# A change to a kernel

A Trainium2 kernel in Tile. Each change is traced through the code before it is run; then its result is given, and at the end why.

## The inputs

From the reference program:

~~~python
D_MODEL = 1024
BATCH = 1
SEQ = 512
DEPTH = 2
D_FF = 2816
N_SUB = 3
W_A = D_MODEL // 2
W_B = D_MODEL // 2
H_A = 8
DH_A = W_A // H_A
G_B = 8
DG_B = W_B // G_B
CONV_A = 4
CONV_B = 31
LRU_C = 8.0
W_C = D_MODEL
H_C = 8
DH_C = W_C // H_C
CHUNK = 128
EPS = 1e-6
kernel_name = "hybrid_rglru_conformer_gmlp_block"
_first_inputs = setup_inputs
_narrow_inputs = setup_inputs
~~~

The reference program's inputs, by name, type and shape:

~~~text
x: float32 [1, 512, 1024]
c: float32 [1, 1024]
ada_w: float32 [2, 1024, 9216]
ada_b: float32 [2, 9216]
norm_pre: float32 [2, 3, 1024]
norm_post: float32 [2, 3, 1024]
ffn_w13: float32 [2, 2, 1024, 5632]
ffn_w2: float32 [2, 2, 2816, 1024]
ab_w_in: float32 [1, 1024, 2048]
a_conv_w: float32 [1, 4, 512]
a_conv_b: float32 [1, 512]
a_gate_w: float32 [1, 8, 64, 128]
a_gate_b: float32 [1, 8, 128]
a_lam: float32 [1, 512]
b_conv_w: float32 [1, 31, 512]
b_conv_b: float32 [1, 512]
b_norm_g: float32 [1, 512]
b_norm_b: float32 [1, 512]
ab_w_out: float32 [1, 1024, 1024]
c_w_in: float32 [1, 1024, 2048]
c_b_in: float32 [1, 2048]
c_norm_g: float32 [1, 1024]
c_norm_b: float32 [1, 1024]
c_w_s: float32 [1, 8, 128, 128]
c_b_s: float32 [1, 8, 128]
c_w_out: float32 [1, 1024, 1024]
~~~

## The kernel

This version passes the check below.

~~~python
from contextlib import ExitStack
import concourse.bass as bass
import concourse.tile as tile
from concourse import mybir
from concourse._compat import with_exitstack
F32 = mybir.dt.float32
F32R = mybir.dt.float32r
I32 = mybir.dt.int32
AF = mybir.ActivationFunctionType
ALU = mybir.AluOpType
ADD, SUB, MUL, MAX, MIN = ALU.add, ALU.subtract, ALU.mult, ALU.max, ALU.min
P = 128
D = 1024
T = 512
KT = D // P
DFF = 2816
CHUNKS = ((0, 7), (7, 14), (14, 22))
NPAIR = 22
EPS = 1e-6
NTAIL = 6
AT1 = (0, 1, 5)
AT2 = (0, 2, 6)
HALVES = ((0, 256), (256, 512))
_VEC = [
    ("ada_b", 144), ("pre", 48), ("post", 48), ("acw", 16), ("acb", 4), ("lam", 4), ("gbr", 4), ("gbi", 4),
    ("bcw", 124), ("bcb", 4), ("bng", 4), ("bnb", 4), ("cbu", 8), ("cng", 8), ("cnb", 8),
]
_OFF = {}
_n = 0
for _name, _w in _VEC:
    _OFF[_name] = (_n, _w)
    _n += _w
NVEC = _n
@with_exitstack
def trunk_kernel(ctx: ExitStack, tc: tile.TileContext, a: dict, out: bass.AP):
    nc = tc.nc
    V, S, PE, G = nc.vector, nc.scalar, nc.tensor, nc.gpsimd
    ctx.enter_context(tc.manual_schedule(engines={nc.tensor.engine}))
    cst = ctx.enter_context(tc.tile_pool(name="cst", bufs=1))
    sb = ctx.enter_context(tc.tile_pool(name="sb", bufs=1))
    ps = ctx.enter_context(tc.tile_pool(name="ps", bufs=1, space=bass.MemoryType.PSUM))
    uid = [0]
    def nm(base):
        uid[0] += 1
        return f"{base}_{uid[0]}"
    def t_tmp(w=T):
        return sb.tile([P, w], F32, tag="tmp", bufs=7, name=nm("tmp"))
    def t_small(w):
        return sb.tile([P, w], F32, tag=f"small{w}", bufs=4, name=nm("sm"))
    def t_hid(dt=F32):
        return sb.tile([P, T], dt, tag="hid", bufs=17, name=nm("hid"))
    def t_y():
        return sb.tile([P, T], F32, tag="y", bufs=8, name=nm("y"))
    def t_raw():
        return sb.tile([P, 1024], F32, tag="raw", bufs=4, name=nm("raw"))
    def t_mm(shape=(P, T)):
        return ps.tile(list(shape), F32, tag="mm", bufs=6, name=nm("mm"))
    def t_st():
        return ps.tile([P, T], F32, tag="st", bufs=2, name=nm("st"))
    cb = cst.tile([P, D], F32, name="cb")
    nc.sync.dma_start(cb, a["c"].partition_broadcast(P))
    vec = cst.tile([P, NVEC], F32, name="vec")
    nc.sync.dma_start(vec, a["vec"])
    def vc(name, i=0, w=None):
        o, n = _OFF[name]
        return vec[:, o + i : o + i + (n - i if w is None else w)]
    ones = cst.tile([P, P], F32, name="ones")
    V.memset(ones, 1.0)
    ident = cst.tile([P, P], F32, name="ident")
    G.affine_select(
        out=ident, in_=ones, pattern=[[-1, P]], compare_op=ALU.is_equal, fill=0.0, base=0, channel_multiplier=1
    )
    th0 = t_raw()
    S.activation(th0, cb, AF.Tanh, scale=0.5)
    V.scalar_tensor_tensor(cb, th0, 1.0, cb, op0=ADD, op1=MUL)
    V.tensor_scalar(cb, cb, 0.5, None, op0=MUL)
    modc = cst.tile([P, 144], F32, name="modc")
    drv = cst.tile([P, 144], F32, name="drv")
    def dcol(ph, typ, f, w=1):
        o = ph * 24 + typ * 8 + f
        return drv[:, o : o + w]
    def ada_block(ph, typ, f):
        i = ph * 24 + typ * 8 + f
        w = t_raw()
        nc.sync.dma_start(w, a["ada_w"][i])
        V.scalar_tensor_tensor(w, w, 1.0, cb, op0=MUL, op1=MUL, accum_out=modc[:, i : i + 1])
    def ada_fin(ph, typ, f, w):
        i = ph * 24 + typ * 8 + f
        m = modc[:, i : i + w]
        d = dcol(ph, typ, f, w)
        n = ph * 8 + f
        if typ == 0:
            V.tensor_tensor(d, m, vc("ada_b", i, w), op=ADD)
            return
        V.tensor_tensor(m, m, vc("ada_b", i, w), op=ADD)
        V.scalar_tensor_tensor(d, m, 1.0, vc("pre" if typ == 1 else "post", n, w), op0=ADD, op1=MUL)
        if typ == 2 and ph % 3 != 1:
            V.tensor_scalar(d, d, 0.5, None, op0=MUL)
    def ada_jobs(ph, typs):
        jobs = []
        for typ in typs:
            for f in range(KT):
                def job(typ=typ, f=f):
                    ada_block(ph, typ, f)
                    if f == KT - 1:
                        ada_fin(ph, typ, 0, KT)
                jobs.append(job)
        return jobs
    bg = []
    def run_bg(n=1):
        for _ in range(n):
            if bg:
                bg.pop(0)()
    def load_w(src, cols):
        raw = t_raw()
        nc.sync.dma_start(raw[:, :cols], src)
        wh = sb.tile([P, 1024], F32R, tag="wh", bufs=8, name=nm("wh"))
        wl = sb.tile([P, 1024], F32R, tag="wl", bufs=8, name=nm("wl"))
        S.activation(wh[:, :cols], raw[:, :cols], AF.Copy)
        V.tensor_tensor(wl[:, :cols], raw[:, :cols], wh[:, :cols].bitcast(F32), op=SUB)
        return wh, wl
    def split(hi, lo, src, scale=None):
        if scale is None:
            S.activation(hi, src, AF.Copy)
            V.tensor_tensor(lo, src, hi.bitcast(F32), op=SUB)
        else:
            S.activation(hi, src, AF.Copy, scale=scale)
            V.scalar_tensor_tensor(lo, src, scale, hi.bitcast(F32), op0=MUL, op1=SUB)
    def mm3(o, w, c0, hi, lo, start, stop, shared=False):
        wh, wl = w[0][:, c0 : c0 + P], w[1][:, c0 : c0 + P]
        PE.matmul(o, lhsT=wl, rhs=hi, start=start, stop=False, skip_group_check=shared)
        PE.matmul(o, lhsT=wh, rhs=hi, start=False, stop=False, skip_group_check=shared)
        PE.matmul(o, lhsT=wh, rhs=lo, start=False, stop=stop, skip_group_check=shared)
    def rsqrt(y, v):
        w = v.shape[1]
        V.tensor_single_scalar(y.bitcast(I32), v.bitcast(I32), 1, op=ALU.logical_shift_right)
        V.tensor_scalar(y.bitcast(I32), y.bitcast(I32), -1.0, float(0x5F3759DF), op0=MUL, op1=ADD)
        V.tensor_scalar(v, v, -0.5, None, op0=MUL)
        q = t_small(w)
        for _ in range(3):
            V.tensor_tensor(q, y, y, op=MUL)
            V.tensor_tensor(q, q, v, op=MUL)
            V.scalar_tensor_tensor(y, q, 1.5, y, op0=ADD, op1=MUL)
    def rms_stat(acc, w):
        n = w // P
        st = t_st()
        for i in range(n):
            PE.matmul(st[:, i : i + 1], lhsT=acc[:, i * P : (i + 1) * P], rhs=ones[:, 0:1], start=True, stop=True)
        v = t_small(n)
        V.tensor_scalar(v, st[:, :n], 1.0 / D, EPS, op0=MUL, op1=ADD)
        y = t_small(n)
        rsqrt(y, v)
        return y
    def rms_bcast(y):
        n = y.shape[1]
        bc = t_st()
        for i in range(n):
            PE.matmul(
                bc[:, i * P : (i + 1) * P], lhsT=y[:, i : i + 1].to_broadcast([P, P]), rhs=ident, start=True, stop=True
            )
        return bc[:, : n * P]
    xs = [cst.tile([P, T], F32, name=f"x{f}") for f in range(KT)]
    hh = [cst.tile([P, T], F32R, name=f"hh{f}") for f in range(KT)]
    hl = [cst.tile([P, T], F32R, name=f"hl{f}") for f in range(KT)]
    for f in range(KT):
        nc.sync.dma_start(xs[f], a["x"][f])
    class SumSq:
        def __init__(self, w):
            self.w = w
            self.acc = None
        def add(self, src):
            if self.acc is None:
                self.acc = sb.tile([P, self.w], F32, tag="acc", bufs=2, name=nm("acc"))
                S.activation(self.acc, src, AF.Square)
                return
            t = t_tmp(self.w)
            S.activation(t, src, AF.Square)
            V.tensor_tensor(self.acc, self.acc, t, op=ADD)
    def pre_h(ph, f, bc, lo, hi):
        t = t_tmp(hi - lo)
        V.scalar_tensor_tensor(t, xs[f][:, lo:hi], dcol(ph, 1, f), bc, op0=MUL, op1=MUL)
        S.activation(hh[f][:, lo:hi], t, AF.Identity, bias=dcol(ph, 0, f))
        V.scalar_tensor_tensor(
            hl[f][:, lo:hi], t, dcol(ph, 0, f), hh[f][:, lo:hi].bitcast(F32), op0=ADD, op1=SUB
        )
    def chain(ph, ys, ssq, lo, hi, last):
        y = rms_stat(ssq.acc, hi - lo)
        yield
        bc = rms_bcast(y)
        sq = SumSq(hi - lo)
        for f in range(KT):
            t = t_tmp(hi - lo)
            V.scalar_tensor_tensor(t, ys[f][:, lo:hi], dcol(ph, 2, f), bc, op0=MUL, op1=MUL)
            V.tensor_tensor(xs[f][:, lo:hi], xs[f][:, lo:hi], t, op=ADD)
            if last:
                nc.sync.dma_start(out[f * P : (f + 1) * P, lo:hi], xs[f][:, lo:hi])
            else:
                sq.add(xs[f][:, lo:hi])
        if last:
            return
        yield
        y = rms_stat(sq.acc, hi - lo)
        yield
        bc = rms_bcast(y)
        for f in range(KT):
            pre_h(ph + 1, f, bc, lo, hi)
    def weave(steps, gen, at):
        for n, step in enumerate(steps):
            step()
            for _ in range(at.count(n)):
                next(gen, None)
        for _ in gen:
            pass
    class PairHead:
        def __init__(self, src, evac):
            self.src, self.evac_pair = src, evac
            self.w = {}
            self.banks = {}
        def units(self, ks):
            for k in ks:
                self.w[k] = load_w(self.src[k], 768)
        def alloc(self, lo, hi):
            if hi - lo == T:
                prs = [(t_mm(), t_mm()) for _ in range(3)]
                self.banks[lo] = [(g[:, :], u[:, :]) for g, u in prs]
                return False
            prs = [t_mm((P, 2, 256)) for _ in range(3)]
            self.banks[lo] = [(t[:, 0, :], t[:, 1, :]) for t in prs]
            return True
        def mm_k(self, k, lo, hi, shared):
            for p in range(3):
                for s in range(2):
                    mm3(
                        self.banks[lo][p][s], self.w[k], (2 * p + s) * P, hh[k][:, lo:hi], hl[k][:, lo:hi],
                        start=(k == 0 and not (shared and s == 1)), stop=(k == KT - 1), shared=shared,
                    )
        def mm(self, lo, hi):
            shared = self.alloc(lo, hi)
            return [lambda k=k: self.mm_k(k, lo, hi, shared) for k in range(KT)]
        def evac(self, lo, hi):
            for p in range(3):
                self.evac_pair(p, *self.banks[lo][p], lo, hi)
    class FFN:
        def __init__(self, ph, n):
            self.ph = ph
            self.r, self.w2 = a[f"w13r{n}"], [a[f"w2{c}{n}"] for c in range(3)]
            self.hid = {}
            self.head = PairHead(a[f"w13h{n}"], self.evac)
        def evac(self, j, g, u, lo, hi):
            if j not in self.hid:
                self.hid[j] = (t_hid(F32R), t_hid(F32R))
            h, l = self.hid[j]
            t = t_tmp(hi - lo)
            S.activation(t, g, AF.Tanh, scale=0.5)
            V.scalar_tensor_tensor(t, t, 1.0, g, op0=ADD, op1=MUL)
            V.scalar_tensor_tensor(t, t, 0.5, u, op0=MUL, op1=MUL)
            split(h[:, lo:hi], l[:, lo:hi], t)
        def pair(self, j):
            wg = load_w(self.r[2 * (j - 3)], 1024)
            g = t_mm()
            for k in range(KT):
                mm3(g, wg, k * P, hh[k], hl[k], k == 0, k == KT - 1)
            run_bg()
            wu = load_w(self.r[2 * (j - 3) + 1], 1024)
            u = t_mm()
            for k in range(KT):
                mm3(u, wu, k * P, hh[k], hl[k], k == 0, k == KT - 1)
            self.evac(j, g, u, 0, T)
        def down(self, c, f, w, lo, hi):
            j0, j1 = CHUNKS[c]
            o = t_mm((P, hi - lo))
            for j in range(j0, j1):
                h, l = self.hid[j]
                mm3(o, w, (j - j0) * P, h[:, lo:hi], l[:, lo:hi], j == j0, j == j1 - 1)
            if c == 0:
                S.activation(self.ys[f][:, lo:hi], o, AF.Copy)
            else:
                V.tensor_tensor(self.ys[f][:, lo:hi], self.ys[f][:, lo:hi], o, op=ADD)
        def w2_unit(self, c, f):
            j0, j1 = CHUNKS[c]
            return load_w(self.w2[c][f], (j1 - j0) * P)
        def rest(self):
            self.ys = [t_y() for _ in range(KT)]
            self.ssq = [SumSq(256) for _ in range(2)]
            for c, (j0, j1) in enumerate(CHUNKS):
                for j in range(max(j0, 3), j1):
                    self.pair(j)
                for f in range(KT if c < 2 else KT - NTAIL):
                    w = self.w2_unit(c, f)
                    self.down(c, f, w, 0, T)
                    if f % 3 == 1:
                        run_bg()
                    if c == 2:
                        for i, (lo, hi) in enumerate(HALVES):
                            self.ssq[i].add(self.ys[f][:, lo:hi])
            self.wt = {f: self.w2_unit(2, f) for f in range(KT - NTAIL, KT)}
        def tail(self, i):
            lo, hi = HALVES[i]
            def step(f):
                self.down(2, f, self.wt[f], lo, hi)
                self.ssq[i].add(self.ys[f][:, lo:hi])
            return [lambda f=f: step(f) for f in range(KT - NTAIL, KT)]
    class Proj:
        def rest_proj(self):
            self.ys = [None] * KT
            self.ssq = [SumSq(256) for _ in range(2)]
            for f in range(KT - NTAIL):
                w = load_w(self.wo[f], 1024)
                self.one(f, w, 0, T)
                for i, (lo, hi) in enumerate(HALVES):
                    self.ssq[i].add(self.ys[f][:, lo:hi])
            self.wt = {f: load_w(self.wo[f], 1024) for f in range(KT - NTAIL, KT)}
        def one(self, f, w, lo, hi):
            o = t_mm((P, hi - lo))
            for k in range(KT):
                mm3(o, w, k * P, self.pr[k][0][:, lo:hi], self.pr[k][1][:, lo:hi], k == 0, k == KT - 1)
            if self.ys[f] is None:
                self.ys[f] = t_y()
            S.activation(self.ys[f][:, lo:hi], o, AF.Copy)
        def tail(self, i):
            lo, hi = HALVES[i]
            def step(f):
                self.one(f, self.wt[f], lo, hi)
                self.ssq[i].add(self.ys[f][:, lo:hi])
            return [lambda f=f: step(f) for f in range(KT - NTAIL, KT)]
    def feat(src, w, c0=0):
        o = t_mm()
        for k in range(KT):
            mm3(o, w, c0 + k * P, hh[k], hl[k], k == 0, k == KT - 1)
        return o
    class MixAB(Proj):
        def __init__(self, ph):
            self.ph = ph
            self.wo = a["ab_out"]
            self.v = {}
            self.pr = [None] * KT
            self.head = PairHead(a["ab_h"], self.evac)
        def evac(self, j, val, gate, lo, hi):
            if j not in self.v:
                self.v[j] = t_y()
            t = t_tmp(hi - lo)
            S.activation(t, gate, AF.Tanh, scale=0.5)
            V.scalar_tensor_tensor(self.v[j][:, lo:hi], t, 1.0, val, op0=ADD, op1=MUL)
        def consts(self):
            self.bw = cst.tile([P, 124], F32, name="bw")
            V.tensor_scalar(self.bw, vc("bcw"), 0.5, None, op0=MUL)
            self.hb = cst.tile([P, 4], F32, name="hb")
            V.tensor_scalar(self.hb, vc("bnb"), 0.5, None, op0=MUL)
            self.grp = cst.tile([P, 2], F32, name="grp")
            V.memset(self.grp, 0.0)
            V.memset(self.grp[0:64, 0:1], 1.0 / 64)
            V.memset(self.grp[64:128, 1:2], 1.0 / 64)
            blk = t_tmp(P)
            V.memset(blk, 0.0)
            V.memset(blk[0:64, 0:64], 1.0 / 64)
            V.memset(blk[64:128, 64:128], 1.0 / 64)
            self.cen = cst.tile([P, P], F32, name="cen")
            V.tensor_tensor(self.cen, ident, blk, op=SUB)
            self.decay()
        def decay(self):
            lam = vc("lam")
            k = lambda n: cst.tile([P, 4], F32, name=n)
            x, n, r, e, q, s = k("dx"), k("dn"), k("dr"), k("de"), k("dq"), k("ds")
            it = cst.tile([P, 4], I32, name="di")
            S.activation(x, lam, AF.Abs)
            V.tensor_scalar(x, x, 87.0, None, op0=MIN)
            V.tensor_scalar(n, x, 1.4426950408889634, 12582912.0, op0=MUL, op1=ADD)
            V.tensor_scalar(n, n, 12582912.0, None, op0=SUB)
            V.scalar_tensor_tensor(r, n, -0.693359375, x, op0=MUL, op1=ADD)
            V.scalar_tensor_tensor(r, n, 2.12194440e-4, r, op0=MUL, op1=ADD)
            V.tensor_scalar(r, r, -1.0, None, op0=MUL)
            coef = [1.0 / 5040, 1.0 / 720, 1.0 / 120, 1.0 / 24, 1.0 / 6, 0.5, 1.0, 1.0]
            V.tensor_scalar(e, r, coef[0], coef[1], op0=MUL, op1=ADD)
            for c in coef[2:]:
                V.tensor_tensor(e, e, r, op=MUL)
                V.tensor_scalar(e, e, c, None, op0=ADD)
            V.tensor_scalar(n, n, -1.0, 127.0, op0=MUL, op1=ADD)
            V.tensor_copy(it, n)
            V.tensor_single_scalar(it, it, 23, op=ALU.logical_shift_left)
            V.tensor_tensor(e, e, it.bitcast(F32), op=MUL)
            V.tensor_scalar(s, e, 2.0, None, op0=ADD)
            V.reciprocal(s, s)
            V.tensor_tensor(s, s, e, op=MUL)
            V.tensor_tensor(q, s, s, op=MUL)
            V.tensor_scalar(r, q, 1.0 / 17, 1.0 / 15, op0=MUL, op1=ADD)
            for c in (13, 11, 9, 7, 5, 3, 1):
                V.tensor_tensor(r, r, q, op=MUL)
                V.tensor_scalar(r, r, 1.0 / c, None, op0=ADD)
            V.tensor_tensor(r, r, s, op=MUL)
            V.tensor_scalar(n, lam, -1.0, 0.0, op0=MUL, op1=MAX)
            V.scalar_tensor_tensor(r, r, 2.0, n, op0=MUL, op1=ADD)
            self.chalf = k("dch")
            V.tensor_scalar(self.chalf, r, 4.0, None, op0=MUL)
            self.cneg = k("dcn")
            V.tensor_scalar(self.cneg, r, -8.0, None, op0=MUL)
        def conv31(self, j):
            v = self.v[j]
            o = t_hid()
            w = lambda s: self.bw[:, j * 31 + 30 - s : j * 31 + 31 - s]
            S.activation(o, v, AF.Identity, bias=vc("bcb", j, 1), scale=w(0))
            for s in range(1, 31):
                V.scalar_tensor_tensor(o[:, s:], v[:, : T - s], w(s), o[:, s:], op0=MUL, op1=ADD)
            return o
        def norm_b(self, j, o):
            c = t_mm()
            PE.matmul(c, lhsT=self.cen, rhs=o, start=True, stop=True)
            cs = t_tmp()
            S.activation(cs, c, AF.Copy)
            sq = t_tmp()
            S.activation(sq, c, AF.Square)
            st = t_st()
            for i in range(4):
                PE.matmul(
                    st[:, 2 * i : 2 * i + 2], lhsT=sq[:, i * P : (i + 1) * P], rhs=self.grp, start=True, stop=True
                )
            v8 = t_small(8)
            V.tensor_scalar(v8, st[:, :8], EPS, None, op0=ADD)
            y8 = t_small(8)
            rsqrt(y8, v8)
            ex = t_tmp()
            V.tensor_copy(
                ex.rearrange("p (i c) -> p i c", c=64), y8.unsqueeze(2).to_broadcast([P, 8, 64])
            )
            bc = t_st()
            for i in range(4):
                PE.matmul(
                    bc[:, i * P : (i + 1) * P], lhsT=ex[:, i * P : (i + 1) * P], rhs=ident, start=True, stop=True
                )
            n = t_tmp()
            V.scalar_tensor_tensor(n, cs, vc("bng", j, 1), bc, op0=MUL, op1=MUL)
            t = t_tmp()
            S.activation(t, n, AF.Tanh, bias=self.hb[:, j : j + 1], scale=0.5)
            S.activation(n, n, AF.Identity, bias=vc("bnb", j, 1))
            V.scalar_tensor_tensor(n, t, 1.0, n, op0=ADD, op1=MUL)
            h, l = t_hid(F32R), t_hid(F32R)
            split(h, l, n, scale=0.5)
            self.pr[4 + j] = (h, l)
        def conv4(self, j, o):
            x = t_y()
            w = lambda s: vc("acw", j * 4 + 3 - s, 1)
            V.tensor_scalar(x, o, w(0), vc("acb", j, 1), op0=MUL, op1=ADD)
            for s in range(1, 4):
                V.scalar_tensor_tensor(x[:, s:], o[:, : T - s], w(s), x[:, s:], op0=MUL, op1=ADD)
            return x
        def gates(self, j, x):
            gr, gi = t_mm(), t_mm()
            PE.matmul(gr, lhsT=self.gw[0][:, j * P : (j + 1) * P], rhs=x, start=True, stop=True)
            PE.matmul(gi, lhsT=self.gw[1][:, j * P : (j + 1) * P], rhs=x, start=True, stop=True)
            r, i = t_tmp(), t_tmp()
            S.activation(r, gr, AF.Sigmoid, bias=vc("gbr", j, 1))
            S.activation(i, gi, AF.Sigmoid, bias=vc("gbi", j, 1))
            V.tensor_tensor(x, i, x, op=MUL)
            return r
        def recur(self, j, x, r, ga):
            t = t_tmp()
            S.activation(t, r, AF.Tanh, scale=self.chalf[:, j : j + 1])
            S.activation(r, r, AF.Exp, scale=self.cneg[:, j : j + 1])
            V.scalar_tensor_tensor(t, r, 1.0, t, op0=ADD, op1=MUL)
            V.tensor_scalar(r, t, -1.0, 1.0, op0=MUL, op1=ADD)
            V.scalar_tensor_tensor(t, t, 2.0, t, op0=SUB, op1=MUL)
            V.tensor_scalar(t, t, -1.0, 1e-30, op0=MUL, op1=MAX)
            S.activation(t, t, AF.Sqrt)
            V.tensor_tensor(t, t, x, op=MUL)
            V.tensor_tensor_scan(x, r, t, 0.0, op0=MUL, op1=ADD)
            V.tensor_tensor(x, x, ga, op=MUL)
            h, l = t_hid(F32R), t_hid(F32R)
            split(h, l, x)
            self.pr[j] = (h, l)
        def rest(self):
            self.gw = [t_hid(), t_hid()]
            for i in range(2):
                nc.sync.dma_start(self.gw[i], a["gate_w"][:, i * T : (i + 1) * T])
            wv = load_w(a["ab_r"][0], 1024)
            val = feat(None, wv)
            wg = load_w(a["ab_r"][1], 1024)
            gate = feat(None, wg)
            self.evac(3, val, gate, 0, T)
            x, r, ga = {}, {}, {}
            acc = {}
            for j in range(4):
                o = feat(None, load_w(a["ab_r"][2 + j], 1024))
                x[j] = self.conv4(j, o)
                r[j] = self.gates(j, x[j])
            for j in range(4):
                o = feat(None, load_w(a["ab_r"][6 + j], 1024))
                ga[j] = t_hid()
                S.activation(ga[j], o, AF.Gelu_apprx_tanh)
                self.recur(j, x[j], r[j], ga[j])
            for j in range(4):
                acc[j] = self.conv31(j)
                self.norm_b(j, acc[j])
            self.rest_proj()
    class MixC(Proj):
        def __init__(self, ph):
            self.ph = ph
            self.wo = a["c_out"]
            self.head = self
            self.w = {}
            self.banks = {}
            self.v = {}
            self.pr = [None] * KT
        def units(self, ks):
            for k in ks:
                self.w[k] = load_w(a["c_v"][k], 1024)
        def mm(self, lo, hi):
            toks = range(lo // P, hi // P)
            groups = [[(t, fh) for t in toks for fh in range(2)]]
            if lo:
                groups = [[(t, fh) for t in toks] for fh in range(2)]
            def step(grp, k):
                if k == 0:
                    for g in grp:
                        self.banks[g] = t_mm()
                wh, wl = self.w[k]
                for t, fh in grp:
                    o = self.banks[t, fh]
                    h, l = hh[k][:, t * P : (t + 1) * P], hl[k][:, t * P : (t + 1) * P]
                    c = slice(fh * T, (fh + 1) * T)
                    PE.matmul(o, lhsT=h, rhs=wl[:, c], start=(k == 0), stop=False)
                    PE.matmul(o, lhsT=h, rhs=wh[:, c], start=False, stop=False)
                    PE.matmul(o, lhsT=l, rhs=wh[:, c], start=False, stop=(k == KT - 1))
            return [lambda g=g, k=k: step(g, k) for g in groups for k in range(KT)]
        def consts(self):
            self.bias = t_raw()
            nc.sync.dma_start(self.bias, a["c_bv"].partition_broadcast(P))
        def spatial(self):
            bs = t_raw()
            nc.sync.dma_start(bs, a["c_bs"].partition_broadcast(P))
            self.ws = [t_hid(), t_hid()]
            self.e = [t_hid(), t_hid()]
            for i in range(2):
                raw = t_tmp()
                nc.sync.dma_start(raw, a["c_ws"][:, i * T : (i + 1) * T])
                G.affine_select(
                    out=self.ws[i], in_=raw, pattern=[[0, 4], [1, P]], compare_op=ALU.is_ge, fill=0.0, base=0,
                    channel_multiplier=-1,
                )
                rs = t_st()
                PE.matmul(rs, lhsT=ones, rhs=self.ws[i], start=True, stop=True)
                for h in range(4):
                    c = slice(h * P, (h + 1) * P)
                    V.scalar_tensor_tensor(
                        self.e[i][:, c], rs[:, c], vc("cnb", 4 * i + h, 1), bs[:, i * T + h * P : i * T + (h + 1) * P],
                        op0=MUL, op1=ADD,
                    )
        def evac(self, lo, hi):
            for t in range(lo // P, hi // P):
                stats = t_small(12)
                for fh in range(2):
                    self.v[t, fh] = t_hid()
                    v = self.v[t, fh]
                    V.tensor_tensor(v, self.banks[t, fh], self.bias[:, fh * T : (fh + 1) * T], op=ADD)
                    S.activation(v, v, AF.Gelu_apprx_tanh)
                    V.bn_stats(stats[:, 6 * fh : 6 * fh + 6], v)
                mv = t_small(2)
                V.bn_aggr(mv, stats)
                ve = t_small(1)
                V.tensor_scalar(ve, mv[:, 1:2], EPS, None, op0=ADD)
                y = t_small(1)
                rsqrt(y, ve)
                for fh in range(2):
                    v = self.v[t, fh]
                    V.tensor_scalar(v, v, mv[:, 0:1], y, op0=SUB, op1=MUL)
        def mixed(self, j, u):
            o = t_mm()
            i, c = j // 4, (j % 4) * P
            for t in range(4):
                PE.matmul(
                    o[:, t * P : (t + 1) * P], lhsT=self.v[t, i][:, c : c + P], rhs=self.ws[i][:, c : c + P],
                    start=True, stop=True,
                )
            m = t_tmp()
            V.scalar_tensor_tensor(
                m.rearrange("p (i c) -> p i c", c=P), o.rearrange("p (i c) -> p i c", c=P), vc("cng", j, 1),
                self.e[i][:, c : c + P].unsqueeze(1).to_broadcast([P, 4, P]), op0=MUL, op1=ADD,
            )
            V.tensor_tensor(m, m, u, op=MUL)
            h, l = t_hid(F32R), t_hid(F32R)
            split(h, l, m)
            self.pr[j] = (h, l)
        def rest(self):
            self.spatial()
            u = {}
            for j in range(KT):
                o = feat(None, load_w(a["c_u"][j], 1024))
                u[j] = t_y()
                S.activation(u[j], o, AF.Gelu_apprx_tanh, bias=vc("cbu", j, 1))
                if j >= 1:
                    self.mixed(j - 1, u[j - 1])
            self.mixed(KT - 1, u[KT - 1])
            self.rest_proj()
    phases = [FFN(0, 0), MixAB(1), FFN(2, 1), FFN(3, 2), MixC(4), FFN(5, 3)]
    ssq = SumSq(T)
    for f in range(KT):
        ssq.add(xs[f])
    bc = rms_bcast(rms_stat(ssq.acc, T))
    bcs = t_tmp()
    S.activation(bcs, bc, AF.Copy)
    ph = phases[0]
    ph.head.alloc(0, T)
    for f in range(KT):
        ada_block(0, 1, f)
        ada_fin(0, 1, f, 1)
        ada_block(0, 0, f)
        ada_fin(0, 0, f, 1)
        ph.head.units([f])
        pre_h(0, f, bcs, 0, T)
        ph.head.mm_k(f, 0, T, False)
    ph.head.evac(0, T)
    bg.extend(ada_jobs(0, (2,)))
    for n, ph in enumerate(phases):
        last = n == len(phases) - 1
        if not last:
            bg.extend(ada_jobs(n + 1, (1, 0, 2)))
        ph.rest()
        run_bg(100)
        if not last:
            nxt = phases[n + 1]
            if hasattr(nxt, "consts"):
                nxt.consts()
            nxt.head.units(range(2))
        for step in ph.tail(0):
            step()
        weave(ph.tail(1), chain(n, ph.ys, ph.ssq[0], 0, 256, last), AT1)
        if last:
            for _ in chain(n, ph.ys, ph.ssq[1], 256, 512, last):
                pass
            break
        nxt.head.units(range(2, KT))
        weave(nxt.head.mm(0, 256), chain(n, ph.ys, ph.ssq[1], 256, 512, last), AT2)
        nxt.head.evac(0, 256)
        for step in nxt.head.mm(256, 512):
            step()
        nxt.head.evac(256, 512)
def _lay_out(i):
    import numpy as np
    i = {k: np.asarray(v) for k, v in i.items()}
    col = lambda v: np.ascontiguousarray(v).reshape(-1, P).T
    o = {}
    o["x"] = i["x"][0].T.reshape(KT, P, T)
    o["c"] = i["c"]
    o["ada_w"] = i["ada_w"].transpose(0, 2, 1).reshape(144, P, D)
    gb = i["a_gate_b"][0]
    taps = lambda w: w[0].reshape(w.shape[1], 4, P).transpose(2, 1, 0).reshape(P, -1)
    o["vec"] = np.concatenate(
        [
            col(i["ada_b"]), col(i["norm_pre"]), col(i["norm_post"]), taps(i["a_conv_w"]), col(i["a_conv_b"]),
            col(i["a_lam"]), col(gb[:, :64]), col(gb[:, 64:]), taps(i["b_conv_w"]), col(i["b_conv_b"]),
            col(i["b_norm_g"]), col(i["b_norm_b"]), col(i["c_b_in"][0, :D]), col(i["c_norm_g"]), col(i["c_norm_b"]),
        ],
        axis=1,
    )
    def kmajor(w, tiles):
        k = w.reshape(w.shape[0] // P, P, w.shape[1] // P, P)
        return k[:, :, tiles].reshape(k.shape[0], P, len(tiles) * P)
    def mmajor(w, tiles):
        k = w.reshape(w.shape[0] // P, P, w.shape[1] // P, P)
        return k[:, :, tiles].transpose(2, 1, 0, 3).reshape(len(tiles), P, k.shape[0] * P)
    for n in range(4):
        w13, w2 = i["ffn_w13"][n // 2, n % 2], i["ffn_w2"][n // 2, n % 2]
        o[f"w13h{n}"] = kmajor(w13, [0, 22, 1, 23, 2, 24])
        o[f"w13r{n}"] = mmajor(w13, [t for j in range(3, NPAIR) for t in (j, j + NPAIR)])
        for c, (j0, j1) in enumerate(CHUNKS):
            o[f"w2{c}{n}"] = mmajor(w2[j0 * P : j1 * P], list(range(KT)))
    w = i["ab_w_in"][0]
    o["ab_h"] = kmajor(w, [8, 12, 9, 13, 10, 14])
    o["ab_r"] = mmajor(w, [11, 15, 4, 5, 6, 7, 0, 1, 2, 3])
    o["ab_out"] = mmajor(i["ab_w_out"][0], list(range(KT)))
    gw = np.zeros((P, 8, P), np.float32)
    for h in range(8):
        s = slice((h % 2) * 64, (h % 2) * 64 + 64)
        gw[s, h // 2, s] = i["a_gate_w"][0, h, :, :64]
        gw[s, 4 + h // 2, s] = i["a_gate_w"][0, h, :, 64:]
    o["gate_w"] = gw.reshape(P, 1024)
    w = i["c_w_in"][0]
    o["c_v"] = kmajor(w, list(range(8, 16)))
    o["c_u"] = mmajor(w, list(range(8)))
    o["c_out"] = mmajor(i["c_w_out"][0], list(range(KT)))
    o["c_ws"] = i["c_w_s"][0].transpose(2, 0, 1).reshape(P, 1024)
    o["c_bv"] = i["c_b_in"][:, D:]
    o["c_bs"] = i["c_b_s"].reshape(1, D)
    return {k: np.ascontiguousarray(v) for k, v in o.items()}
def kernel(**inputs):
    import numpy as _np
    import concourse.bacc as _bacc
    import concourse.tile as _tile
    from concourse import mybir as _mybir
    from concourse.bass_utils import run_bass_kernel_spmd as _run
    nc = _bacc.Bacc("TRN2", target_bir_lowering=False, num_devices=1)
    arrays, args = {}, {}
    for name, v in _lay_out(inputs).items():
        arrays[f"in_{name}_dram"] = v
        args[name] = nc.dram_tensor(
            f"in_{name}_dram", v.shape, _mybir.dt.from_np(v.dtype), kind="ExternalInput"
        ).ap()
    out = nc.dram_tensor("out_0_dram", (D, T), F32, kind="ExternalOutput").ap()
    with _tile.TileContext(nc) as tc:
        trunk_kernel(tc, args, out)
    r = _run(nc, [arrays], core_ids=[0])
    return _np.ascontiguousarray(r.results[0]["out_0_dram"].T)[None]
~~~

## The check

Each version is built for the chip and then run in the instruction-level simulator with its race detector on. The run must end, and the outputs must be finite and agree with the reference within bounds. A version can fail by a data race, a semaphore race, a deadlock, NaN or inf, wrong values, a read of memory that it has not written, or a refusal by the build. The simulator fills memory that was never written with NaN and refuses most reads of bytes that still belong to an earlier tile. Tile gives a tile its slot at its first write; tiles of one tag take their slots in the order in which the code first writes them, while other ready work may be reordered; a deadlock over slots is found when the kernel is built.

## Change 1, to the kernel above

~~~diff
--- before.py
+++ after.py
@@ -18,6 +18,11 @@
 NPAIR = 22
 EPS = 1e-6
 NTAIL = 6
+TMP = 4
+TMPH = 7
+NPOOL = 12
+PUMP = 6
+NPART = 3
 AT1 = (0, 1, 5)
 AT2 = (0, 2, 6)
 HALVES = ((0, 256), (256, 512))
@@ -44,9 +49,11 @@
         uid[0] += 1
         return f"{base}_{uid[0]}"
     def t_tmp(w=T):
-        return sb.tile([P, w], F32, tag="tmp", bufs=7, name=nm("tmp"))
+        if w == 256:
+            return sb.tile([P, w], F32, tag="tmph", bufs=TMPH, name=nm("tmph"))
+        return sb.tile([P, w], F32, tag="tmp", bufs=TMP, name=nm("tmp"))
     def t_small(w):
-        return sb.tile([P, w], F32, tag=f"small{w}", bufs=4, name=nm("sm"))
+        return sb.tile([P, w], F32, tag=f"small{w}", bufs=6, name=nm("sm"))
     def t_hid(dt=F32):
         return sb.tile([P, T], dt, tag="hid", bufs=17, name=nm("hid"))
     def t_y():
@@ -131,26 +138,31 @@
         PE.matmul(o, lhsT=wl, rhs=hi, start=start, stop=False, skip_group_check=shared)
         PE.matmul(o, lhsT=wh, rhs=hi, start=False, stop=False, skip_group_check=shared)
         PE.matmul(o, lhsT=wh, rhs=lo, start=False, stop=stop, skip_group_check=shared)
-    def rsqrt(y, v):
-        w = v.shape[1]
-        V.tensor_single_scalar(y.bitcast(I32), v.bitcast(I32), 1, op=ALU.logical_shift_right)
-        V.tensor_scalar(y.bitcast(I32), y.bitcast(I32), -1.0, float(0x5F3759DF), op0=MUL, op1=ADD)
+    def rsqrt(src, scale):
+        w = src.shape[1]
+        v, y, q = t_small(w), t_small(w), t_small(w)
+        V.tensor_scalar(v, src, scale, EPS, op0=MUL, op1=ADD)
+        V.tensor_scalar(y.bitcast(I32), v.bitcast(I32), -0.5, float(0x5F3759DF), op0=MUL, op1=ADD)
         V.tensor_scalar(v, v, -0.5, None, op0=MUL)
-        q = t_small(w)
         for _ in range(3):
-            V.tensor_tensor(q, y, y, op=MUL)
-            V.tensor_tensor(q, q, v, op=MUL)
-            V.scalar_tensor_tensor(y, q, 1.5, y, op0=ADD, op1=MUL)
+            if w <= 2:
+                for i in range(w):
+                    c = slice(i, i + 1)
+                    V.tensor_scalar(q[:, c], y[:, c], y[:, c], v[:, c], op0=MUL, op1=MUL)
+                for i in range(w):
+                    c = slice(i, i + 1)
+                    V.tensor_scalar(y[:, c], q[:, c], 1.5, y[:, c], op0=ADD, op1=MUL)
+            else:
+                V.tensor_tensor(q, y, y, op=MUL)
+                V.tensor_tensor(q, q, v, op=MUL)
+                V.scalar_tensor_tensor(y, q, 1.5, y, op0=ADD, op1=MUL)
+        return y
     def rms_stat(acc, w):
         n = w // P
         st = t_st()
         for i in range(n):
             PE.matmul(st[:, i : i + 1], lhsT=acc[:, i * P : (i + 1) * P], rhs=ones[:, 0:1], start=True, stop=True)
-        v = t_small(n)
-        V.tensor_scalar(v, st[:, :n], 1.0 / D, EPS, op0=MUL, op1=ADD)
-        y = t_small(n)
-        rsqrt(y, v)
-        return y
+        return rsqrt(st[:, :n], 1.0 / D)
     def rms_bcast(y):
         n = y.shape[1]
         bc = t_st()
@@ -170,12 +182,12 @@
             self.acc = None
         def add(self, src):
             if self.acc is None:
-                self.acc = sb.tile([P, self.w], F32, tag="acc", bufs=2, name=nm("acc"))
+                self.acc = t_tmp(T) if self.w == T else sb.tile([P, 256], F32, tag="acc", bufs=4, name=nm("acc"))
                 S.activation(self.acc, src, AF.Square)
                 return
             t = t_tmp(self.w)
             S.activation(t, src, AF.Square)
-            V.tensor_tensor(self.acc, self.acc, t, op=ADD)
+            G.tensor_tensor(self.acc, self.acc, t, op=ADD)
     def pre_h(ph, f, bc, lo, hi):
         t = t_tmp(hi - lo)
         V.scalar_tensor_tensor(t, xs[f][:, lo:hi], dcol(ph, 1, f), bc, op0=MUL, op1=MUL)
@@ -395,45 +407,53 @@
             V.tensor_scalar(self.cneg, r, -8.0, None, op0=MUL)
         def conv31(self, j):
             v = self.v[j]
-            o = t_hid()
             w = lambda s: self.bw[:, j * 31 + 30 - s : j * 31 + 31 - s]
-            S.activation(o, v, AF.Identity, bias=vc("bcb", j, 1), scale=w(0))
-            for s in range(1, 31):
-                V.scalar_tensor_tensor(o[:, s:], v[:, : T - s], w(s), o[:, s:], op0=MUL, op1=ADD)
-            return o
-        def norm_b(self, j, o):
-            c = t_mm()
-            PE.matmul(c, lhsT=self.cen, rhs=o, start=True, stop=True)
+            pool = [s for s in range(31) if s * NPOOL // 31 != (s - 1) * NPOOL // 31]
+            ap, ad = t_hid(), t_mm()
+            S.activation(ap, v, AF.Identity, bias=vc("bcb", j, 1), scale=w(0))
+            V.memset(ad[:, 0:1], 0.0)
+            V.tensor_scalar(ad[:, 1:], v[:, : T - 1], w(1), None, op0=MUL)
+            yield
+            for s in range(2, 31):
+                if s in pool:
+                    p = t_tmp()
+                    S.activation(p[:, s:], v[:, : T - s], AF.Copy, scale=w(s))
+                    G.tensor_tensor(ap[:, s:], ap[:, s:], p[:, s:], op=ADD)
+                else:
+                    V.scalar_tensor_tensor(ad[:, s:], v[:, : T - s], w(s), ad[:, s:], op0=MUL, op1=ADD)
+                    yield
+            V.tensor_tensor(ap, ap, ad, op=ADD)
+            self.cv[j] = ap
+            yield
+        def norm_b(self, j):
+            c = t_st()
+            PE.matmul(c, lhsT=self.cen, rhs=self.cv[j], start=True, stop=True)
             cs = t_tmp()
             S.activation(cs, c, AF.Copy)
             sq = t_tmp()
             S.activation(sq, c, AF.Square)
+            yield
             st = t_st()
             for i in range(4):
                 PE.matmul(
                     st[:, 2 * i : 2 * i + 2], lhsT=sq[:, i * P : (i + 1) * P], rhs=self.grp, start=True, stop=True
                 )
-            v8 = t_small(8)
-            V.tensor_scalar(v8, st[:, :8], EPS, None, op0=ADD)
-            y8 = t_small(8)
-            rsqrt(y8, v8)
+            y8 = rsqrt(st[:, :8], 1.0)
             ex = t_tmp()
-            V.tensor_copy(
-                ex.rearrange("p (i c) -> p i c", c=64), y8.unsqueeze(2).to_broadcast([P, 8, 64])
-            )
+            V.tensor_copy(ex.rearrange("p (i c) -> p i c", c=64), y8.unsqueeze(2).to_broadcast([P, 8, 64]))
+            yield
             bc = t_st()
             for i in range(4):
                 PE.matmul(
                     bc[:, i * P : (i + 1) * P], lhsT=ex[:, i * P : (i + 1) * P], rhs=ident, start=True, stop=True
                 )
-            n = t_tmp()
-            V.scalar_tensor_tensor(n, cs, vc("bng", j, 1), bc, op0=MUL, op1=MUL)
+            V.scalar_tensor_tensor(cs, cs, vc("bng", j, 1), bc, op0=MUL, op1=MUL)
             t = t_tmp()
-            S.activation(t, n, AF.Tanh, bias=self.hb[:, j : j + 1], scale=0.5)
-            S.activation(n, n, AF.Identity, bias=vc("bnb", j, 1))
-            V.scalar_tensor_tensor(n, t, 1.0, n, op0=ADD, op1=MUL)
+            S.activation(t, cs, AF.Tanh, bias=self.hb[:, j : j + 1], scale=0.5)
+            S.activation(cs, cs, AF.Identity, bias=vc("bnb", j, 1))
+            V.scalar_tensor_tensor(cs, t, 1.0, cs, op0=ADD, op1=MUL)
             h, l = t_hid(F32R), t_hid(F32R)
-            split(h, l, n, scale=0.5)
+            split(h, l, cs, scale=0.5)
             self.pr[4 + j] = (h, l)
         def conv4(self, j, o):
             x = t_y()
@@ -470,26 +490,78 @@
             self.gw = [t_hid(), t_hid()]
             for i in range(2):
                 nc.sync.dma_start(self.gw[i], a["gate_w"][:, i * T : (i + 1) * T])
-            wv = load_w(a["ab_r"][0], 1024)
-            val = feat(None, wv)
-            wg = load_w(a["ab_r"][1], 1024)
-            gate = feat(None, wg)
+            x, r = {}, {}
+            self.cv = {}
+            conv = [self.conv31(j) for j in range(4)]
+            norms = []
+            def pump(n):
+                for _ in range(n):
+                    while conv:
+                        if next(conv[0], 0) is None:
+                            break
+                        conv.pop(0)
+                        norms.append(self.norm_b(3 - len(conv)))
+            def nstep(n=1):
+                for _ in range(n):
+                    if norms and next(norms[0], 0) == 0:
+                        norms.pop(0)
+            val = feat(None, load_w(a["ab_r"][0], 1024))
+            pump(PUMP)
+            gate = feat(None, load_w(a["ab_r"][1], 1024))
+            pump(PUMP)
             self.evac(3, val, gate, 0, T)
-            x, r, ga = {}, {}, {}
-            acc = {}
             for j in range(4):
                 o = feat(None, load_w(a["ab_r"][2 + j], 1024))
+                if j:
+                    r[j - 1] = self.gates(j - 1, x[j - 1])
                 x[j] = self.conv4(j, o)
-                r[j] = self.gates(j, x[j])
+                pump(PUMP)
+                nstep()
             for j in range(4):
                 o = feat(None, load_w(a["ab_r"][6 + j], 1024))
-                ga[j] = t_hid()
-                S.activation(ga[j], o, AF.Gelu_apprx_tanh)
-                self.recur(j, x[j], r[j], ga[j])
-            for j in range(4):
-                acc[j] = self.conv31(j)
-                self.norm_b(j, acc[j])
-            self.rest_proj()
+                if j == 0:
+                    r[3] = self.gates(3, x[3])
+                ga = t_hid()
+                S.activation(ga, o, AF.Gelu_apprx_tanh)
+                self.recur(j, x[j], r[j], ga)
+                pump(PUMP)
+                nstep()
+            self.ys = [None] * KT
+            self.ssq = [SumSq(256) for _ in range(2)]
+            self.wt = {f: load_w(self.wo[f], 1024) for f in range(KT)}
+            part = {}
+            for f in range(NPART):
+                part[f] = t_mm()
+                self.acc_k(part[f], f, range(4), 0, T)
+                pump(PUMP)
+                nstep()
+            pump(1000)
+            nstep(100)
+            for f in range(KT - NTAIL):
+                self.acc_k(part[f], f, range(4, KT), 0, T)
+                self.put(f, part[f], 0, T)
+                for i, (lo, hi) in enumerate(HALVES):
+                    self.ssq[i].add(self.ys[f][:, lo:hi])
+            self.part = part
+        def acc_k(self, o, f, ks, lo, hi):
+            for k in ks:
+                mm3(o, self.wt[f], k * P, self.pr[k][0][:, lo:hi], self.pr[k][1][:, lo:hi], k == 0, k == KT - 1)
+        def put(self, f, o, lo, hi):
+            if self.ys[f] is None:
+                self.ys[f] = t_y()
+            S.activation(self.ys[f][:, lo:hi], o, AF.Copy)
+        def tail(self, i):
+            lo, hi = HALVES[i]
+            def step(f):
+                if f in self.part:
+                    o = self.part[f][:, lo:hi]
+                    self.acc_k(o, f, range(4, KT), lo, hi)
+                else:
+                    o = t_mm((P, hi - lo))
+                    self.acc_k(o, f, range(KT), lo, hi)
+                self.put(f, o, lo, hi)
+                self.ssq[i].add(self.ys[f][:, lo:hi])
+            return [lambda f=f: step(f) for f in range(KT - NTAIL, KT)]
     class MixC(Proj):
         def __init__(self, ph):
             self.ph = ph
@@ -554,10 +626,7 @@
                     V.bn_stats(stats[:, 6 * fh : 6 * fh + 6], v)
                 mv = t_small(2)
                 V.bn_aggr(mv, stats)
-                ve = t_small(1)
-                V.tensor_scalar(ve, mv[:, 1:2], EPS, None, op0=ADD)
-                y = t_small(1)
-                rsqrt(y, ve)
+                y = rsqrt(mv[:, 1:2], 1.0)
                 for fh in range(2):
                     v = self.v[t, fh]
                     V.tensor_scalar(v, v, mv[:, 0:1], y, op0=SUB, op1=MUL)
~~~

### Trace

1. Hunks in order.
 - Constants: `TMP = 4`, `TMPH = 7`, `NPOOL = 12`, `PUMP = 6`, `NPART = 3`.
 - `t_tmp`: width 256 goes to tag `tmph` (7 slots); all other widths stay in `tmp`, now 4 slots instead of 7. `small*` goes to 6.
 - `rsqrt(src, scale)`: allocates v, y and q itself and uses per-column pointer scalars for w <= 2.
 - `SumSq`: the wide accumulator comes from `tmp`, the half one from `acc` with 4 slots; the add moves to `G`.
 - `conv31`: a generator with `ap` in `hid`, `ad` in PSUM `mm`, and Pool-side products in `tmp`.
 - `norm_b`: a generator with three sections; `c`, `st`, `bc` in `st`; `cs`, `sq`, `ex`, `t` in `tmp`.
 - `MixAB.rest`, `acc_k`, `put`, `tail`: interleaving through `pump` and `nstep`; partial sums in three `mm` banks.
 - `MixC.evac`: uses the new `rsqrt`.

2. Space. `tmp` plus `tmph` is 4·2048 + 7·1024 = 15360 B against 7·2048 = 14336 B. `acc` is 4·1024 B, against 2 slots of up to 2048 B. The `small` growth is a few hundred bytes. Growth is about 1.4 KiB, so no further sum is formed.

3. Operands. `G.tensor_tensor(ap[:, s:], ap[:, s:], p[:, s:], op=ADD)` and the `SumSq` add touch only SBUF. The Trainium skill's PSUM page forbids GpSimd any PSUM operand, and `ad` is touched by `V` alone. `ad` is written in fp32, a 4-byte dtype, which that page allows. `V.tensor_tensor(ap, ap, ad, op=ADD)` has one PSUM input. Each suspicion closes on these lines.

4. `rsqrt`. Shifting right by one and multiplying by -1 becomes one multiply by -0.5 on the integer value. The difference is half a unit plus fp32 rounding of the seed, and three Newton rounds follow. For w <= 2, `q = y*y*v` and `y = (q+1.5)*y` are unchanged in value. This closes.

5. Conv taps. `pool` contains s=0 (0 against -12//31 = -1), then s=3 (36//31 = 1 against 0), and so on, 12 values in all. s=1 gives 0 and 0, so it is on Vector, matching `V.tensor_scalar(ad[:, 1:], ...)`; column 0 is written by the memset. From 2 to 30 there are 11 Pool taps and 18 Vector taps. Yields per conv are 1 + 18 + 1 = 20; the 21st `next` returns 0, pops, and appends `norm_b(3 - len(conv))`, which is j=0 for the first. Every tap is used once.

6. `pump` in `rest`. The first calls stand after val, after gate, and in j=0..3 of the first loop. Steps reach 6, 12, 18 after j=0. At j=1 the 19th and 20th finish conv 0, the 21st `next` pops it and creates norm 0, and conv 1 starts. `nstep()` directly after runs section one of norm 0. So norm 0's sections fall at j=1 (`cs`, `sq`), j=2 (`ex`) and j=3 (`t`).

7. `mm` slots. In the first loop the live tiles are one `o`, `gr`, `gi` and one `ad`: at most four or so of six. Later three `part` banks and one `ad` are live. No cycle appears here from the counts.

8. `tmp` slots, four of them. `gates` is unchanged: `r, i = t_tmp(), t_tmp()`, width T, tag `tmp`. `r` is returned and kept until `recur(j, ...)` in the second loop. Does the tag still hold everything that must live together? The passing code had seven: r0..r3 plus `i` plus working tiles.

9. By hand, first loop:
 - j=1: `gates(0)` writes r0, i0; i0 is freed by `V.tensor_tensor(x, i, x, op=MUL)`. Pump products `p` come and go. `nstep` writes cs0, sq0. Held: r0, cs0, sq0.
 - j=2: `gates(1)` writes r1, filling four. i1 needs a slot. sq0's last readers are the `st` matmuls, which stand later in PE order, behind gr1 and gi1 but independent of i1. So sq0 can be freed and i1 gets its slot. Products of conv 1 then recycle one slot, and ex0 takes it. Held: r0, cs0, r1, ex0.
 - j=3: `gates(2)` writes r2. ex0 is freed by the `bc` matmuls, again later in PE order and independent of r2. r2 takes that slot. Held: r0, cs0, r1, r2.

10. Next in tag order is i2. Who can free a slot?
 - r0 is last read in `recur(0)`, whose first line `t = t_tmp()` and its write come later in the tag order.
 - r1 and r2 wait for `recur(1)` and `recur(2)`, later still.
 - cs0 is last read by `split(h, l, cs, scale=0.5)`, after `V.scalar_tensor_tensor(cs, t, 1.0, cs, ...)`, which needs norm 0's `t`. That `t` is also a `tmp` tile written after i2 and after the conv products of the j=3 pump.

 Tiles of one tag are first written in code order, so `t` cannot overtake i2. i2 waits for a slot, every holder waits for a tile behind i2. The reordering of other ready work does not help, since each release needs a later `tmp` tile.

11. Could the count in step 9 be off by a norm section? A check independent of the norms: at second-loop j=0, `r[3] = self.gates(3, x[3])` is written before `self.recur(j, x[j], r[j], ga)`. Then r0, r1, r2, r3 fill all four slots and i3 is a fifth tile. r0 can be freed only by `recur(0)`, whose `t` follows i3. The cycle holds even if no norm tile were live.

12. Remaining places. Norm work: three sections per norm, `nstep(100)` covers four, so all `pr[4..7]` exist before `range(4, KT)` is read. `part[2]` is started over 512 columns and finished by halves with start=False; the `has_written` bits stay set for both halves by the Trainium skill's PSUM page. How the builder's group check treats that split is not shown, so it carries no weight beyond a small doubt about a refusal.

13. Weighing. The slot cycle over `tmp` is certain on every schedule: five simultaneously required tiles against `TMP = 4`. It is found when the kernel is built, before any value is computed. A builder refusal over accumulation groups is only a possibility. The forecast is a deadlock over slots of tag `tmp`, met at i2 in `gates(2)`.

Verdict before the run: it deadlocks (chance of passing: 3 in 100).

### Result

The version deadlocked.

~~~text
DeadlockException: Deadlock detected!
Tile tmp_624_3886 (needed by I-3888, InstActivation from kernel.py::471) is waiting for a slot of tag 'tmp' of pool 'sb' (bufs=4); all of that tag's slots are held by tmp_589_3733, tmp_597_3761, tmp_605_3800, tmp_623_3885.
Tile wh_713_4269 (needed by I-4271, InstActivation from kernel.py::126) is waiting for a slot of tag 'wh' of pool 'sb' (bufs=8); all of that tag's slots are held by wh_654_4008, wh_671_4096, wh_687_4176, wh_698_4239, wh_701_4245, wh_704_4251, wh_707_4257, wh_710_4263.
Tile raw_794_4587 (needed by I-4588, InstDMACopy from kernel.py::123) is waiting for a slot of tag 'raw' of pool 'sb' (bufs=4); all of that tag's slots are held by raw_712_4267, raw_715_4273, raw_718_4279, raw_791_4581.
If the tiles on a line above must be live at the same time, raise bufs= for their tag or give some of them another tag.
  line 766, in kernel: with _tile.TileContext(nc) as tc:
~~~

## Trying a fix

Step 10 found this fault: tmp_624 is i2 (line 471), and the holders of bufs=4 are r0 (tmp_589), cs0 (tmp_597), r1 (tmp_605) and r2 (tmp_623). The `wh` and `raw` waits likely follow. The long-lived `r` needs another tag; `hid` has room.

~~~diff
--- before.py
+++ after.py
@@ -467,5 +467,5 @@
             PE.matmul(gr, lhsT=self.gw[0][:, j * P : (j + 1) * P], rhs=x, start=True, stop=True)
             PE.matmul(gi, lhsT=self.gw[1][:, j * P : (j + 1) * P], rhs=x, start=True, stop=True)
-            r, i = t_tmp(), t_tmp()
+            r, i = t_hid(), t_tmp()
             S.activation(r, gr, AF.Sigmoid, bias=vc("gbr", j, 1))
             S.activation(i, gi, AF.Sigmoid, bias=vc("gbi", j, 1))
~~~

With `r` gone, `tmp` holds at most two norm tiles and one transient, three of four. In code order `hid` peaks at 16 of 17: by the end of the second loop every `r` is dead and 13 tiles remain, then later norms add theirs. No space is added. The remaining risk is a fault the deadlock hid, chiefly `part[2]`, opened over 512 columns and closed by halves, which a group check may refuse. A pass is more likely than not. Chance of passing: 76 in 100.

The patched version stopped with an error in the simulator.

~~~text
RuntimeError: I-4760: start=False matmul into mm_739_4373 outside an open accumulation group in that PSUM bank (none started, already stopped, or the data belongs to another group): missing start=True?
~~~

### A second try, on top of the first

The first fault is gone; a second, which the deadlock hid, shows. Counting `nm` names, wt[7] takes 718 to 720 and part[0] 721, so `mm_739` is part[2]. After `units(range(2))` ends at I-4592, `tail(0)` uses 17 numbers for f=2 and 30 for each of f=3 to 7, so I-4760 is the first matmul of `tail(1)` on part[2]. Its group opened once over 512 columns. `acc_k(o, f, range(4, KT), lo, hi)` ends with stop at k=7 in the first half, so the second half meets a closed group. The group must run to its one stop over the same columns before either half is read. Finishing all 512 columns in `tail(0)` supplies that, keeps NPART = 3 and reads no open group. parts 0 and 1 already finish whole.

~~~diff
--- before.py
+++ after.py
@@ -556,5 +556,6 @@
                 if f in self.part:
                     o = self.part[f][:, lo:hi]
-                    self.acc_k(o, f, range(4, KT), lo, hi)
+                    if i == 0:
+                        self.acc_k(self.part[f], f, range(4, KT), 0, T)
                 else:
                     o = t_mm((P, hi - lo))
~~~

part[2] now has one start, one stop and one column range, and both halves are copied out only after the stop. `pr[4..7]` exist by then, and `wt[2]` dies earlier than before. Slot counts do not grow: part[2] keeps its bank until the first step of `tail(1)`, beside short-lived `o` tiles. What remains is a fault in values not yet compared, such as the seed in `rsqrt` or the split convolution; both look sound by the trace. Chance of passing: 86 in 100.

The patched version passed the check.

The second run confirms that `t_hid()` for `r` ends the deadlock; the last confirms the whole-width finish of part[2]. Together the patches cure both faults for the check (not run on a chip), giving up the matmuls of part[2]'s second half inside `tail(1)`. "over the same columns before either half is read" is too strong: the second run accepted the first half's 256-column matmuls in the group opened over 512, and by the Trainium skill's PSUM page hardware allows a synchronised read within a group. That run refused only the second half's start=False matmul after a stop.

## Why change 1 failed

Same-tag tiles are first written in code order (a stated rule), so at each first write a tag needs a slot for the new tile and one for every earlier tile that cannot be freed without this tile or a later one of the tag. Before the change `bufs=7` and norms run after all `recur` calls protected these lines.

The second rule is the check's: a start=False matmul without `skip_group_check` needs an open group. By that PSUM page, `last_mm` clears no bits on hardware, so there the second half would have added to its partial sums; the last patch meets the check's rule and removes no fault that the page gives for the chip. Before the change each `tail` half opened its own tile.

On a chip. The build stops while the instructions are being ordered, so no program exists and nothing reaches a chip.

The trace in hindsight. Steps 9 and 10 decided the first result: "Held: r0, cs0, r1, r2", with i2 next. Step 11's independent case also holds: r0 to r3 fill four slots and i3 precedes `recur(0)`; that point was not reached. Step 12's doubt about the group check on `part[2]` came true in the second run, so "a small doubt" weighed it too lightly, though its point about the `has_written` bits stands. Steps 12 and 13 placed that refusal in the builder; it came from the simulator.

To carry over. When a change cuts a tag's slots or interleaves another routine drawing on it, list the tiles still live at each new first write in code order. Where they fill the slots, check that some holder can be freed without the new tile or a later tile of that tag. Where an accumulation group is finished in pieces, check that no piece closes it for the next.
